# A change to a kernel

A Trainium2 kernel in raw Bass. Each change is traced through the code before it is run; then its result is given, and at the end why.

## The inputs

From the reference program:

~~~python
D_MODEL = 1024
BATCH = 1
SEQ = 512
DEPTH = 2
DEC_BATCH = 8
DEC_SEQ = 1
PAST_LEN = 2048
PAGE_SIZE = 128
EPS = 1e-6
N_SUB = 3
MACARON_W = 0.5
D_FF = 2816
HG_HEADS = 8
HG_KEY = 128
HG_VAL = 128
HG_WIDTH = HG_HEADS * HG_VAL
HG_CHUNK = 64
SSM_HEADS = 16
SSM_HEAD_DIM = 64
SSM_INNER = SSM_HEADS * SSM_HEAD_DIM
SSM_GROUPS = 4
SSM_STATE = 128
SSM_CONV = 4
SSM_CONV_CH = SSM_INNER + 2 * SSM_GROUPS * SSM_STATE
SSM_CHUNK = 64
AB_SIZES = (HG_HEADS * HG_KEY, HG_HEADS * HG_KEY, HG_WIDTH, HG_WIDTH, SSM_INNER, SSM_CONV_CH, SSM_HEADS)
AB_IN = sum(AB_SIZES)
AB_OUT = HG_WIDTH + SSM_INNER
MLA_HEADS = 16
MLA_Q_RANK = 512
MLA_KV_RANK = 256
MLA_NOPE = 128
MLA_ROPE = 64
MLA_V = 128
MLA_SCALE = (MLA_NOPE + MLA_ROPE) ** -0.5
ROPE_THETA = 10000.0
Q_BLOCK = 128
kernel_name = "hgrn2_ssd_mla_macaron_adaln_step"
F32 = jnp.float32
~~~

The reference program's inputs, by name, type and shape:

~~~text
x_prompt: float32 [1, 512, 1024]
x_sample: float32 [8, 1, 1024]
c_prompt: float32 [1, 1024]
c_sample: float32 [8, 1024]
state_hgrn: float32 [8, 8, 128, 128]
state_ssm: float32 [8, 16, 128, 64]
state_conv: float32 [8, 3, 2048]
cache_ckv: float32 [160, 128, 256]
cache_kpe: float32 [160, 128, 64]
page_table: int32 [8, 16]
ada_w: float32 [2, 1024, 9216]
ada_b: float32 [2, 9216]
norm_pre: float32 [2, 3, 1024]
norm_post: float32 [2, 3, 1024]
ffn_wg: float32 [2, 2, 1024, 2816]
ffn_wu: float32 [2, 2, 1024, 2816]
ffn_wd: float32 [2, 2, 2816, 1024]
w_in_ab: float32 [1024, 7184]
w_out_ab: float32 [2048, 1024]
hg_lb_logits: float32 [3, 1024]
hg_norm: float32 [1024]
ssm_conv_w: float32 [4, 2048]
ssm_conv_b: float32 [2048]
ssm_dt_bias: float32 [16]
ssm_a_log: float32 [16]
ssm_d: float32 [16]
ssm_norm: float32 [1024]
mla_w_dq: float32 [1024, 512]
mla_g_q: float32 [512]
mla_w_uq: float32 [512, 3072]
mla_w_dkv: float32 [1024, 320]
mla_g_kv: float32 [256]
mla_w_uk: float32 [256, 16, 128]
mla_w_uv: float32 [256, 16, 128]
mla_w_o: float32 [2048, 1024]
~~~

## The kernel

This version passes the check below. Parts that the changes do not touch are left out, as marked.

~~~python
from contextlib import ExitStack
import numpy as np
import concourse.bass as bass
from concourse import mybir
F32 = mybir.dt.float32
I32 = mybir.dt.int32
ALU = mybir.AluOpType
ACT = mybir.ActivationFunctionType
AX_X = mybir.AxisListType.X
P = 128
D = 1024
DC = D // P
NP_ = 512
NB = 8
T = NP_ + NB
HT = T // 2
FC = 2816 // P
NSEQ = 1 + NB
NMOD = 3 * DC
EPS = 1e-6
CH = 128
NCH = NP_ // CH
LEVELS = (64, 32, 16, 8, 4, 2, 1)
HG = 8
SG_ = 4
GH = 4
HD = 64
MH = 16
RC = 2
ROPE = 64
# ... lines 31 to 36 stand in the diff
_at = 0
# ... lines 38 to 42 left out
def constants():
# ... lines 44 to 59 left out
    half = ROPE // 2
# ... lines 61 to 68 left out
    own = np.full((16, NB, NB), NEG)
# ... lines 70 to 75 left out
    return t, masks
# ... lines 77 to 83 stand in the diff
            if sub != 1:
                LOADS["up", s] = n
# ... lines 86 to 102 left out
def build_program(nc, A, O):
    ctx = ExitStack()
    with ctx:
        def sb(name, shape, dt=F32):
            return ctx.enter_context(nc.sbuf_tensor(name, shape, dt))
        def sem(name):
            return ctx.enter_context(nc.semaphore(name))
        PS = ctx.enter_context(nc.psum_tensor("PS", [P, 8, 512], F32))
        CT = sb("consts", [P, N_CONST])
        MSK = sb("level_masks", [P, len(LEVELS), P], I32)
        X = sb("residual", [P, DC, T])
        H = sb("hidden", [P, DC, T])
        Y = sb("sub_out", [P, DC, T])
        R = sb("inv_rms", [P, T])
        MOD = sb("modulation", [P, NMOD, NSEQ])
        AM = sb("pre_scale", [P, DC, NSEQ])
        GM = sb("post_scale", [P, DC, NSEQ])
# ... lines 120 to 130 stand in the diff
        IDENT, ONES = const("ident"), const("ones")
        class Arena:
            def __init__(self, t, start=0):
                self.t, self.at = t, start
            def take(self, *shape, rows=P):
                n = int(np.prod(shape))
                ap = self.t[0:rows, self.at:self.at + n]
                self.at += n
                assert self.at <= self.t.shape[1], self.at
                if len(shape) == 1:
                    return ap
                names = "abcd"[:len(shape)]
                return ap.rearrange(f"p ({' '.join(names)}) -> p {' '.join(names)}",
                                    **{k: v for k, v in zip(names, shape)})
        ar = Arena(BIG)
        GU = ar.take(FC, T)
        SILU = ar.take(2, T)
        ar = Arena(BIG)
# ... lines 149 to 168 left out
        yar = Arena(Y[:].rearrange("p a b -> p (a b)"))
# ... lines 170 to 172 left out
        ar = Arena(BIG, mix0)
# ... lines 174 to 206 left out
        yar = Arena(Y[:].rearrange("p a b -> p (a b)"))
# ... lines 208 to 211 left out
        ar = Arena(BIG, mix0)
# ... lines 213 to 215 left out
        KPE = ar.take(T)
        QL = ar.take(RC, MH, NB)
        QPS = ar.take(MH, NB, rows=ROPE)
# ... lines 219 to 231 left out
        SNB = ar.take(2, 4)
# ... lines 233 to 254 stand in the diff
        sums_ready = sem("sums_ready")
# ... lines 256 to 259 left out
        gu_ready = sem("gu_ready")
        silu_ready = sem("silu_ready")
        gu_taken = sem("gu_taken")
        y_ready = sem("y_ready")
# ... lines 264 to 270 stand in the diff
        h_exp = sem("h_exp")
# ... lines 272 to 301 left out
        g_proj = sem("g_proj")
# ... lines 303 to 338 left out
        m_proj = sem("m_proj")
# ... lines 340 to 354 left out
        p_k = sem("p_k")
# ... lines 356 to 360 left out
        p_pt = sem("p_pt")
# ... lines 362 to 369 stand in the diff
        b_ex = sem("b_ex")
        b_pn = sem("b_pn")
        b_pt = sem("b_pt")
        b_ptc = sem("b_ptc")
        b_o = sem("b_o")
# ... lines 375 to 377 left out
        def fencer(eng):
            state = [0]
            def fence():
                state[0] += 1
                eng.drain().then_inc(stage_done, 1)
                eng.wait_ge(stage_done, 3 * state[0])
            return fence
        def pair(bank, cols=HT, rows=P):
# ... lines 386 to 388 left out
        def apart(eng):
            eng.sem_inc(wait_passed, 1)
        def w_ready(pe, base, i, jj):
            slot = (base + jj) % 2
            pe.wait_ge(w_arrived[slot], i * 16 + 16 * ((base + jj) // 2 + 1))
            return slot
        @block.sync
        def _(sp):
            sp.dma_start(CT[:, :], A["const"]).then_inc(const_in, 16)
            sp.dma_start(MSK[:, :, :], A["masks"]).then_inc(const_in, 16)
            sp.dma_start(X[:, :, :], A["x"]).then_inc(const_in, 16)
            sp.dma_start(CS[:, :, :], A["c"]).then_inc(const_in, 16)
            sp.dma_start(ADB[:, :, :], A["ada_b"]).then_inc(const_in, 16)
            sp.dma_start(NPRE[:, :, :], A["norm_pre"]).then_inc(const_in, 16)
            sp.dma_start(NPOST[:, :, :], A["norm_post"]).then_inc(const_in, 16)
            sp.dma_start(TABLE[:, :], A["page_table"]).then_inc(const_in, 16)
            def load(base, i, jj, tiles, src):
                slot = (base + jj) % 2
                sp.wait_ge(w_free, i * 2 + (base + jj + 1))
                sp.dma_start(W[:, slot, 0:tiles * P], src).then_inc(w_arrived[slot], 16)
# ... lines 409 to 413 left out
            def down(s, src, tiles, first):
                base = LOADS["down", s]
# ... lines 416 to 421 stand in the diff
                if layer == 0:
                    with sp.Fori(0, HG) as h:
# ... lines 424 to 429 left out
                else:
                    base = LOADS["latent"]
                    load(base, 0, 0, 16, A["mla_dq"][0])
                    load(base, 0, 1, 16, A["mla_dq"][1])
                    load(base, 0, 2, 24, A["mla_dkv"])
# ... lines 435 to 448 stand in the diff
                ffn_up(layer * 3 + 2, layer * 2 + 1)
                down(layer * 3 + 2, A["ffn_wd"], FC, (layer * 2 + 1) * DC)
        @block.gpsimd
# ... lines 452 to 465 stand in the diff
            with pool.Fori(0, HG) as h:
                pool.wait_ge(h_done, h + 1)
                apart(pool)
                pool.dma_start(S0, A["state_hgrn"][h]).then_inc(s_loaded, 16)
                pool.wait_ge(h_s, h + 1)
                apart(pool)
                pool.dma_start(O["hgrn_prompt"][h], ST[:, NCH - 1, :]).then_inc(out_stored, 16)
                pool.wait_ge(s_new, h + 1)
                apart(pool)
# ... lines 475 to 481 stand in the diff
                pool.wait_ge(g_done, g + 1)
                apart(pool)
                pool.dma_start(STC, A["state_conv"][g]).then_inc(st_in, 16)
                pool.dma_start(SM0, A["state_ssm"][g]).then_inc(st_in, 16)
# ... lines 486 to 495 left out
                apart(pool)
# ... lines 497 to 513 stand in the diff
        @block.tensor
        def _(pe):
            fence = fencer(pe)
            pe.sem_inc(w_free, 2)
# ... lines 518 to 524 left out
            def tiles(slot, first, n):
# ... lines 526 to 540 stand in the diff
                product(0, [ONES] * DC, rows_of(Y, DC)).then_inc(sums_ready, 1)
# ... lines 542 to 545 left out
            def ffn_up(s, n):
                base = LOADS["up", s]
                with pe.Fori(0, FC // 2) as i:
                    for jj in range(2):
                        slot = w_ready(pe, base, i, jj)
                        pe.wait_ge(gu_taken, i * 2 + (n * FC + jj + 1))
# ... lines 552 to 559 stand in the diff
                with pe.Fori(0, DC // 2) as i:
                    for jj in range(2):
# ... lines 562 to 569 stand in the diff
                with pe.Fori(0, HG) as h:
                    pe.wait_ge(h_done, h + 1)
# ... lines 572 to 579 stand in the diff
                    for c in range(NCH):
                        for k in range(DC):
                            pe.matmul(PS[:, 6, c * P:(c + 1) * P], H[:, k, c * CH:(c + 1) * CH], wi[k],
                                      start=(k == 0), stop=(k == DC - 1))
# ... lines 584 to 591 stand in the diff
                                         const("sel", NB)[:, b * P:(b + 1) * P], VS, start=True, stop=True)
# ... lines 593 to 597 left out
                    for n in range(1 + len(LEVELS)):
# ... lines 599 to 601 left out
                        for c in range(NCH):
                            cc = slice(c * CH, (c + 1) * CH)
# ... lines 604 to 615 left out
                    for c in range(NCH):
                        cc = slice(c * CH, (c + 1) * CH)
# ... lines 618 to 629 left out
            def ssm():
                fence()
                pe.wait_ge(g_in, 80)
                product(0, [DTW[:, k, :] for k in range(DC)], rows_of(H, DC), rows=16).then_inc(d_pe, 1)
# ... lines 634 to 637 left out
                pe.transpose(PS[0:NB, 3, 0:16], DT[:, NP_:T], IDENT[0:16, 0:16]).then_inc(d_pe, 1)
                fence()
                with pe.Fori(0, SG_) as g:
                    pe.wait_ge(g_done, g + 1)
# ... lines 642 to 656 stand in the diff
                        for x in range(2):
# ... lines 658 to 672 left out
                    for c in range(NCH):
                        cc = slice(c * CH, (c + 1) * CH)
# ... lines 675 to 688 left out
                    for j in range(GH):
                        lo = (j % 2) * HD
                        for c in range(NCH):
                            cc = slice(c * CH, (c + 1) * CH)
# ... lines 693 to 707 left out
            def mla():
                base = LOADS["latent"]
                for c in range(4):
# ... lines 711 to 724 stand in the diff
                product(0, [ONES] * 2, rows_of(QN, 2)).then_inc(m_ss, 1)
                product(2, [const("perm")], [QR]).then_inc(m_perm, 1)
# ... lines 727 to 731 left out
                def head_pair(i, jj):
                    n = i * 2 + jj
                    slot = w_ready(pe, LOADS["pairs"], i, jj)
                    pe.wait_ge(p_oc, n * 2 + 2)
                    for c in range(3):
                        product(2 * c, tiles(slot, 4 * ((c + 2) % 3), 4), rows_of(CQ, 4)).then_inc(p_q, 1)
                    pe.wait_ge(p_qc, n * 3 + 3)
                    product(0, [const("perm")], [QR]).then_inc(p_perm, 1)
# ... lines 740 to 753 left out
                    for hh in range(2):
                        for k in range(RC):
# ... lines 756 to 763 stand in the diff
                    pe.wait_ge(p_vc, n + 1)
# ... lines 765 to 772 left out
                    for hh in range(2):
# ... lines 774 to 780 left out
                        for kb in range(4):
# ... lines 782 to 819 stand in the diff
                    for k in range(RC):
                        last = pe.matmul(PS[:, 0, hh * NB:(hh + 1) * NB], W[:, slot, (k * 8 + hh) * P:(k * 8 + hh + 1) * P],
# ... lines 822 to 824 left out
                pe.sem_inc(w_free, 1)
                slot = w_ready(pe, LOADS["uv"], 0, 1)
# ... lines 827 to 832 left out
                pe.sem_inc(w_free, 1)
# ... lines 834 to 841 stand in the diff
                    ssm()
# ... lines 843 to 851 left out
        def _(act):
# ... lines 853 to 856 left out
            def pre_norm(s):
                for c in range(DC):
                    act.activation(Y[:, c, :], X[:, c, :], ACT.Square).then_inc(pre_sq, 1)
                root(2 * s + 1)
                for c in range(DC):
                    act.wait_ge(xr_ready, s * DC + c + 1)
                    act.activation(H[:, c, 0:NP_], H[:, c, 0:NP_], ACT.Identity, bias=MOD[:, c, 0:1],
                                   scale=AM[:, c, 0:1])
# ... lines 865 to 868 left out
            def ffn_up(n):
# ... lines 870 to 881 stand in the diff
            def hgrn():
                act.wait_ge(lb_exp, 1)
                act.activation(LB, LB, ACT.Exp).then_inc(lb_exp, 1)
                fence()
# ... lines 886 to 893 stand in the diff
                    act.activation(BB, FG[:, 0:NP_], ACT.Ln).then_inc(h_lf, 1)
                    act.wait_ge(h_d, h * 9 + 1)
                    act.activation(EB, BB, ACT.Exp).then_inc(h_ex, 1)
                    act.wait_ge(h_d, h * 9 + 2)
                    act.activation(KD, KD, ACT.Exp).then_inc(h_ex, 1)
                    for n in range(len(LEVELS)):
                        act.wait_ge(h_d, h * 9 + (3 + n))
                        act.activation(DL[:, n, :], DL[:, n, :], ACT.Exp).then_inc(h_ex, 1)
                    act.wait_ge(h_kt, h + 1)
                    act.activation(KDT.rearrange("p a b -> p (a b)"), PS[:, 4, :], ACT.Copy).then_inc(h_kdt, 1)
# ... lines 904 to 909 left out
                    act.activation(R[:, :], R[:, :], ACT.Exp, scale=-0.5).then_inc(h_r, 1)
                fence()
            def ssm():
# ... lines 913 to 915 left out
                act.activation(SMS[:, 2:3], SMS[:, 1:2], ACT.Exp).then_inc(d_act, 1)
# ... lines 917 to 923 left out
                with act.Fori(0, SG_) as g:
# ... lines 925 to 936 stand in the diff
                    act.wait_ge(g_xt, g + 1)
                    act.activation(EA.rearrange("p a b -> p (a b)"), PS[:, 7, 256:256 + GH * NB], ACT.Exp)
                    act.wait_ge(g_bc, g + 1)
                    for j in range(GH):
                        act.activation(CEX[:, j, :], PS[:, j, :], ACT.Exp).then_inc(g_bcx, 1)
                    act.wait_ge(g_wl, g + 1)
                    act.activation(WL.rearrange("p a b -> p (a b)"), WL.rearrange("p a b -> p (a b)"), ACT.Exp)
                    act.activation(EL.rearrange("p a b -> p (a b)"), EL.rearrange("p a b -> p (a b)"),
                                   ACT.Exp).then_inc(g_wle, 1)
                    for j in range(GH):
                        act.wait_ge(g_seg, g * 4 + (j + 1))
                        act.activation(SEG[:, j, :], SEG[:, j, :], ACT.Exp).then_inc(g_sege, 1)
# ... lines 949 to 955 left out
                    act.activation(R[:, :], R[:, :], ACT.Exp, scale=-0.5).then_inc(g_r, 1)
                fence()
# ... lines 958 to 963 stand in the diff
                    act.wait_ge(m_proj, 5 + c)
# ... lines 965 to 970 stand in the diff
                    act.activation(R[:, :], R[:, :], ACT.Sqrt).then_inc(m_root, 1)
# ... lines 972 to 974 left out
                with act.Fori(0, MH // 4) as i:
                    for jj in range(2):
                        n = i * 2 + jj
                        for c in range(3):
                            act.wait_ge(p_q, n * 3 + (c + 1))
                            dst = QR if c == 0 else QN[:, c - 1, :]
                            act.activation(two(dst), pair(2 * c), ACT.Copy).then_inc(p_qc, 1)
                        act.wait_ge(p_v, n + 1)
# ... lines 983 to 988 stand in the diff
                                nk = (qb + 1) * P
                                act.wait_ge(p_mx, n * 8 + (hh * 4 + qb + 1))
                                act.activation(PR[:, hh, qb, 0:nk], PS[:, 4 * hh + qb, 0:nk], ACT.Exp,
                                               bias=SNB[:, hh, qb:qb + 1], scale=SCALE,
                                               accum_out=SRS[:, hh, qb:qb + 1]).then_inc(p_pr, 1)
                        for hh in range(2):
# ... lines 995 to 997 left out
                            for kb in range(4):
                                last = act.activation(PTR[:, kb, 0:NP_ - kb * P], PS[:, 4 * hh + kb, 0:NP_ - kb * P],
                                                      ACT.Copy)
                            last.then_inc(p_ptc, 1)
# ... lines 1002 to 1017 stand in the diff
                    act.activation(OC[:, 8 * n:8 * n + 8, NP_:T],
                                   PS[:, n, 0:8 * NB].rearrange("p (a b) -> p a b", a=8), ACT.Copy)
                fence()
# ... lines 1021 to 1028 stand in the diff
                    ssm()
# ... lines 1030 to 1035 left out
        @block.vector
# ... lines 1037 to 1043 stand in the diff
            dve.sem_inc(h_done, 1)
            dve.sem_inc(h_ptk, 4)
            def bcast(ap, axis, n):
                ap = ap.unsqueeze(axis)
                shape = list(ap.shape)
# ... lines 1049 to 1059 stand in the diff
                ts(two(R[:, :]), pair(0), 1.0 / width, EPS, ALU.mult, ALU.add).then_inc(var_ready, 1)
# ... lines 1061 to 1313 left out
            def mla():
# ... lines 1315 to 1334 left out
                with dve.Fori(0, MH // 4) as i:
                    for jj in range(2):
# ... lines 1337 to 1356 left out
                        for hh in range(2):
                            for qb in range(4):
                                nk = (qb + 1) * P
                                dve.wait_ge(p_pr, n * 8 + (hh * 4 + qb + 1))
                                dve.reciprocal(SRI[:, hh, qb:qb + 1], SRS[:, hh, qb:qb + 1])
                                dve.drain()
# ... lines 1363 to 1392 stand in the diff
                tt(two(TMP), pair(bank), two(const("sin")), ALU.mult)
                tt(dst, QR, const("cos"), ALU.mult)
                dve.drain()
                return tt(dst, dst, TMP, ALU.add)
            dve.wait_ge(const_in, 128)
# ... lines 1398 to 1405 stand in the diff
                    ssm()
                elif s == 4:
# ... lines 1408 to 1414 stand in the diff
def _lay_out(v):
    cat = np.concatenate
    c = np.ascontiguousarray
    out = {}
    out["const"], out["masks"] = constants()
# ... lines 1420 to 1426 stand in the diff
    g, u = (v[n].reshape(4, DC, P, FC, P).transpose(0, 3, 2, 1, 4).reshape(4 * FC, P, DC * P)
# ... lines 1428 to 1435 left out
    cc = _tiled(w[:, 6656:7168], DC, SG_)
    out["w_hgrn"] = np.stack([cat([q, f], axis=2), cat([i, gate], axis=2)], axis=1).reshape(2 * HG, P, 2 * DC * P)
    out["w_ssm"] = np.stack([cat([xs[0::2], xs[1::2], b], axis=2), cat([cc, z[0::2], z[1::2]], axis=2)],
                            axis=1).reshape(2 * SG_, P, 3 * DC * P)
# ... lines 1440 to 1449 left out
        return cat([xs, bc], axis=2).transpose(1, 3, 2, 0)
# ... lines 1451 to 1468 left out
    out["mla_uv"] = v["mla_w_uv"].reshape(RC, P, 2, 8 * P).transpose(2, 1, 0, 3).reshape(2, P, 16 * P)
    out["mla_wo"] = _tiled(v["mla_w_o"], 16, DC).reshape(DC, P, 16 * P)
# ... lines 1471 to 1479 stand in the diff
_OUTS = {"y": (P, DC, T), "hgrn_prompt": (HG, P, P), "hgrn_sample": (HG, P, NB, P),
         "ssm_prompt": (SG_, P, GH, HD), "ssm_sample": (SG_, P, NB, GH, HD),
         "conv_prompt": (SG_, P, 4, 3), "conv_sample": (SG_, P, 4, 3, NB), "ckv": (P, RC, T), "kpe": (ROPE, T)}
def kernel(**inputs):
# ... lines 1484 to 1488 left out
    A = {n: nc.dram_tensor(f"in_{n}", a.shape, _mybir.dt.from_np(a.dtype), kind="ExternalInput").ap()
# ... lines 1490 to 1495 left out
    ckv = o["ckv"].transpose(2, 1, 0).reshape(T, RC * P)
    kpe = o["kpe"].T
    def rows(a):
# ... lines 1499 to 1508 left out
~~~

## The check

Each version is built for the chip and then run in the instruction-level simulator with its race detector on. The run must end, and the outputs must be finite and agree with the reference within bounds. A version can fail by a data race, a semaphore race, a deadlock, NaN or inf, wrong values, a read of memory that it has not written, or a refusal by the build. The simulator fills memory that was never written with NaN and refuses most reads of bytes that still belong to an earlier tile.

## Change 1, to the kernel above

~~~diff
--- before.py
+++ after.py
@@ -31,6 +31,7 @@
 PAGE = 128
 NPAGE = 16
 PAST = PAGE * NPAGE
+PAGE_W = 4 * PAGE + 64
 SCALE = float((128 + 64) ** -0.5)
 NEG = -1e30
 _COLS = {}
@@ -77,7 +78,8 @@
 WS = 24
 LOADS = {}
 def _plan():
-    n = 0
+    LOADS["mod"] = 0
+    n = NMOD // 3
     for layer in range(2):
         for sub in range(3):
             s = layer * 3 + sub
@@ -120,11 +122,11 @@
         CS = sb("silu_c", [P, DC, NSEQ])
         CE = sb("exp_c", [P, DC, NSEQ])
         W = sb("weight_ring", [P, 2, WS * P])
-        AD = sb("ada_ring", [P, 4, DC * P])
+        AD = sb("ada_chunks", [P, 3 * DC * P])
         ADB = sb("ada_bias", [P, 6, NMOD])
         NPRE = sb("norm_pre", [P, 6, DC])
         NPOST = sb("norm_post", [P, 6, DC])
-        BIG = sb("arena", [P, 22400])
+        BIG = sb("arena", [P, 23600])
         def const(name, rows=P):
             a0, a1 = _COLS[name]
             return CT[0:rows, a0:a1]
@@ -233,22 +235,24 @@
         SRS = ar.take(2, 4)
         SRI = ar.take(2, 4)
         ar = Arena(BIG, mla0)
-        KT = ar.take(RC, PAST)
-        KN_ = ar.take(NPAGE, RC * P)
         QLB = ar.take(RC, MH)
-        QPB = ar.take(MH, rows=ROPE)
+        QPB = ar.take(2, MH)
+        RDG = ar.take(MH, rows=MH)
         PTD = ar.take(NPAGE + 1, MH)
-        DST = ar.take(8, rows=MH)
+        DST = ar.take(12, rows=MH)
+        PD = ar.take(PAST + NB, rows=MH)
         har = Arena(H[:].rearrange("p a b -> p (a b)"))
-        KPT = har.take(PAST, rows=ROPE)
-        PD = har.take(PAST + NB, rows=MH)
+        yar = Arena(Y[:].rearrange("p a b -> p (a b)"))
+        PAGES = [[ar.take(PAGE_W) for _ in range(NPAGE)],
+                 [har.take(PAGE_W) for _ in range(7)] + [yar.take(PAGE_W) for _ in range(7)]
+                 + [ar.take(PAGE_W) for _ in range(2)]]
         TABLE = sb("page_table", [1, NB * NPAGE], I32)
         stage_done = sem("stage_done")
         const_in = sem("const_in")
         wait_passed = sem("wait_passed")
         w_arrived = [sem("w_arrived0"), sem("w_arrived1")]
         w_free = sem("w_free")
-        ada_arrived = [sem(f"ada_arrived{c}") for c in range(4)]
+        ada_arrived = sem("ada_arrived")
         mod_ready = sem("mod_ready")
         mod_taken = sem("mod_taken")
         pre_sq = sem("pre_sq")
@@ -264,7 +268,7 @@
         y_taken = sem("y_taken")
         out_stored = sem("out_stored")
         c_exp = sem("c_exp")
-        N_FENCES = 37
+        N_FENCES = 32
         vec_in = sem("vec_in")
         lb_exp = sem("lb_exp")
         h_proj = sem("h_proj")
@@ -362,8 +366,8 @@
         p_ptc = sem("p_ptc")
         p_o = sem("p_o")
         p_oc = sem("p_oc")
-        k_in = sem("k_in")
-        k_free = sem("k_free")
+        k_in = [sem("k_in0"), sem("k_in1")]
+        k_free = [sem("k_free0"), sem("k_free1")]
         b_q = sem("b_q")
         b_sc = sem("b_sc")
         b_mx = sem("b_mx")
@@ -416,6 +420,12 @@
                 with sp.Fori(0, DC // 2) as i:
                     for jj in range(2):
                         load(base, i, jj, tiles, src[i * 2 + (first + jj)])
+                        if s < 5:
+                            sp.wait_ge(mod_taken, i * 6 + ((s + 1) * NMOD + 3 * jj + 3))
+                            sp.dma_start(AD[:, :], A["ada_w"][i * 2 + ((s + 1) * 8 + jj)]).then_inc(ada_arrived, 16)
+            with sp.Fori(0, NMOD // 6) as i:
+                for jj in range(2):
+                    load(0, i, jj, 24, A["ada_w"][i * 2 + jj])
             for layer in range(2):
                 ffn_up(layer * 3, layer * 2)
                 down(layer * 3, A["ffn_wd"], FC, layer * 2 * DC)
@@ -435,14 +445,13 @@
                     with sp.Fori(0, MH // 4) as i:
                         for jj in range(2):
                             load(LOADS["pairs"], i, jj, 24, A["mla_pairs"][i * 2 + jj])
-                    with sp.Fori(0, NB) as b:
-                        sp.wait_ge(k_free, b + 1)
-                        for pg in range(NPAGE):
-                            page = sp.value_load(TABLE[0:1, bass.ds(b * NPAGE + pg, 1)], min_val=0,
-                                                 max_val=A["ckvT"].shape[0] - 1)
-                            sp.dma_start(KT[:, :, pg * PAGE:(pg + 1) * PAGE], A["ckvT"][page]).then_inc(k_in, 16)
-                            sp.dma_start(KN_[:, pg, :], A["ckv"][page]).then_inc(k_in, 16)
-                            sp.dma_start(KPT[:, pg * PAGE:(pg + 1) * PAGE], A["kpeT"][page]).then_inc(k_in, 16)
+                    with sp.Fori(0, NB // 2) as b:
+                        for bb in range(2):
+                            sp.wait_ge(k_free[bb], b + 1)
+                            for pg in range(NPAGE):
+                                page = sp.value_load(TABLE[0:1, bass.ds(b * (2 * NPAGE) + (bb * NPAGE + pg), 1)],
+                                                     min_val=0, max_val=A["pages"].shape[0] - 1)
+                                sp.dma_start(PAGES[bb][pg], A["pages"][page]).then_inc(k_in[bb], 16)
                     load(LOADS["uv"], 0, 0, 16, A["mla_uv"][0])
                     load(LOADS["uv"], 0, 1, 16, A["mla_uv"][1])
                     down(4, A["mla_wo"], 16, 0)
@@ -452,14 +461,6 @@
         def _(pool):
             pool.sem_inc(s_stored, 1)
             pool.sem_inc(st_ok, 1)
-            def ada(s):
-                with pool.Fori(0, NMOD // 4) as i:
-                    for c in range(4):
-                        pool.wait_ge(mod_taken, i * 4 + (s * NMOD + c + 1))
-                        apart(pool)
-                        pool.dma_start(AD[:, c, :], A["ada_w"][i * 4 + (s * NMOD + c)]).then_inc(ada_arrived[c], 16)
-            ada(0)
-            ada(1)
             pool.wait_ge(stage_done, 3 * 5)
             pool.dma_start(LB, A["lb_logits"]).then_inc(vec_in, 16)
             pool.dma_start(HVEC[:, 2, :], A["hg_norm"]).then_inc(vec_in, 16)
@@ -475,7 +476,7 @@
                 pool.dma_start(O["hgrn_sample"][h], S0).then_inc(out_stored, 16)
                 pool.wait_ge(out_stored, h * 32 + 32)
                 pool.sem_inc(s_stored, 1)
-            pool.wait_ge(stage_done, 3 * 9)
+            pool.wait_ge(stage_done, 3 * 8)
             for dst, name in ((CW, "conv_w"), (DSK, "ssm_d"), (SNW, "ssm_norm"), (DTW, "w_dt"), (SMS[:, 0:2], "ssm_small")):
                 pool.dma_start(dst, A[name]).then_inc(g_in, 16)
             with pool.Fori(0, SG_) as g:
@@ -497,17 +498,13 @@
                 pool.dma_start(O["ssm_sample"][g], SM0).then_inc(st_out, 16)
                 pool.wait_ge(st_out, g * 80 + 80)
                 pool.sem_inc(st_ok, 1)
-            ada(2)
-            ada(3)
-            pool.wait_ge(stage_done, 3 * 24)
+            pool.wait_ge(stage_done, 3 * 21)
             pool.dma_start(GQ, A["mla_gq"]).then_inc(m_cks, 16)
             pool.dma_start(GKV, A["mla_gkv"]).then_inc(m_cks, 16)
-            ada(4)
             pool.wait_ge(m_norm, 3)
             pool.dma_start(O["ckv"], CKV).then_inc(out_stored, 16)
             pool.dma_start(O["kpe"], KPE[0:ROPE, :]).then_inc(out_stored, 16)
             pool.wait_ge(out_stored, 32 * HG + 32)
-            ada(5)
             pool.wait_ge(stage_done, 3 * N_FENCES)
             pool.dma_start(O["y"], X[:, :, :]).then_inc(out_stored, 16)
             pool.wait_ge(out_stored, 32 * HG + 48)
@@ -526,15 +523,18 @@
                 return [W[:, slot, (first + k) * P:(first + k + 1) * P] for k in range(n)]
             def rows_of(buf, n):
                 return [buf[:, k, :] for k in range(n)]
-            def modulation(s):
-                with pe.Fori(0, NMOD // 4) as i:
-                    for c in range(4):
-                        pe.wait_ge(ada_arrived[c], i * 16 + (16 * 6 * s + 16))
-                        pe.wait_ge(mod_taken, i * 4 + (s * NMOD + c + 1))
-                        for k in range(DC):
-                            last = pe.matmul(PS[:, 4 + c, 0:NSEQ], AD[:, c, k * P:(k + 1) * P],
-                                             CS[:, k, :], start=(k == 0), stop=(k == DC - 1))
-                        last.then_inc(mod_ready, 1)
+            def mod_chunks(s, i, jj, tile):
+                for c in range(3):
+                    pe.wait_ge(mod_taken, i * 6 + (s * NMOD + 3 * jj + c + 1))
+                    for k in range(DC):
+                        last = pe.matmul(PS[:, 4 + c, 0:NSEQ], tile(c * DC + k), CS[:, k, :],
+                                         start=(k == 0), stop=(k == DC - 1))
+                    last.then_inc(mod_ready, 1)
+            def modulation():
+                with pe.Fori(0, NMOD // 6) as i:
+                    for jj in range(2):
+                        slot = w_ready(pe, LOADS["mod"], i, jj)
+                        mod_chunks(0, i, jj, lambda t: W[:, slot, t * P:(t + 1) * P])
                 fence()
             def pre_norm(s):
                 pe.wait_ge(pre_sq, DC * (s + 1))
@@ -552,8 +552,6 @@
                         product(4 * jj, tiles(slot, 0, DC), rows_of(H, DC))
                         last = product(4 * jj + 2, tiles(slot, DC, DC), rows_of(H, DC))
                         last.then_inc(gu_ready, 1)
-                        pe.wait_ge(gu_ready, i * 2 + (n * FC + jj + 1))
-                        pe.sem_inc(w_free, 1)
                 fence()
             def down(s, src, nk):
                 base = LOADS["down", s]
@@ -562,8 +560,9 @@
                         slot = w_ready(pe, base, i, jj)
                         pe.wait_ge(y_taken, i * 2 + (s * DC + jj + 1))
                         product(2 * jj, tiles(slot, 0, nk), rows_of(src, nk)).then_inc(y_ready, 1)
-                        pe.wait_ge(y_ready, i * 2 + (s * DC + jj + 1))
-                        pe.sem_inc(w_free, 1)
+                        if s < 5:
+                            pe.wait_ge(ada_arrived, i * 32 + (16 * (8 * s + jj + 1)))
+                            mod_chunks(s + 1, i, jj, lambda t: AD[:, t * P:(t + 1) * P])
                 fence()
             def hgrn():
                 fence()
@@ -572,8 +571,6 @@
                     slot = w_ready(pe, LOADS["hgrn"], h, 0)
                     product(0, tiles(slot, 0, DC), rows_of(H, DC)).then_inc(h_proj, 1)
                     product(2, tiles(slot, DC, DC), rows_of(H, DC)).then_inc(h_proj, 1)
-                    pe.wait_ge(h_proj, h * 4 + 2)
-                    pe.sem_inc(w_free, 1)
                     slot = w_ready(pe, LOADS["hgrn"], h, 1)
                     product(4, tiles(slot, DC, DC), rows_of(H, DC)).then_inc(h_proj, 1)
                     wi = tiles(slot, 0, DC)
@@ -584,8 +581,6 @@
                     for k in range(DC):
                         last = pe.matmul(PS[0:NB, 7, 0:P], H[:, k, NP_:T], wi[k], start=(k == 0), stop=(k == DC - 1))
                     last.then_inc(h_proj, 1)
-                    pe.wait_ge(h_proj, h * 4 + 4)
-                    pe.sem_inc(w_free, 1)
                     pe.wait_ge(h_v, h + 1)
                     for b in range(NB):
                         last = pe.matmul(PS[:, 6 + b // 4, (b % 4) * P:(b % 4 + 1) * P],
@@ -642,15 +637,11 @@
                     slot = w_ready(pe, LOADS["ssm"], g, 0)
                     for c in range(3):
                         product(2 * c, tiles(slot, c * DC, DC), rows_of(H, DC)).then_inc(g_proj, 1)
-                    pe.wait_ge(g_proj, g * 6 + 3)
-                    pe.sem_inc(w_free, 1)
                     slot = w_ready(pe, LOADS["ssm"], g, 1)
                     product(6, tiles(slot, 0, DC), rows_of(H, DC)).then_inc(g_proj, 1)
                     for c in range(2):
                         pe.wait_ge(g_raw, g * 4 + (c + 1))
                         product(2 * c, tiles(slot, (c + 1) * DC, DC), rows_of(H, DC)).then_inc(g_proj, 1)
-                    pe.wait_ge(g_proj, g * 6 + 6)
-                    pe.sem_inc(w_free, 1)
                     pe.wait_ge(g_x, g + 1)
                     pe.wait_ge(g_raw, g * 4 + 4)
                     for c in range(NCH):
@@ -711,14 +702,10 @@
                     if c % 2 == 0:
                         slot = w_ready(pe, base, 0, c // 2)
                     product(2 * c, tiles(slot, (c % 2) * DC, DC), rows_of(H, DC)).then_inc(m_proj, 1)
-                pe.wait_ge(m_proj, 4)
-                pe.sem_inc(w_free, 2)
                 slot = w_ready(pe, base, 0, 2)
                 for c in range(3):
                     pe.wait_ge(m_copy, c + 2)
                     product(2 * (c + 1), tiles(slot, c * DC, DC), rows_of(H, DC)).then_inc(m_proj, 1)
-                pe.wait_ge(m_proj, 7)
-                pe.sem_inc(w_free, 1)
                 product(0, [ONES] * 4, rows_of(Y[:, 4:8, :], 4)).then_inc(m_ss, 1)
                 pe.wait_ge(m_copy, 7)
                 pe.wait_ge(m_var, 1)
@@ -756,8 +743,6 @@
                             last = pe.matmul(PS[:, 4 + hh, :], uk[hh * 2 + k], CKV[:, k, 0:NP_],
                                              start=(k == 0), stop=(k == RC - 1))
                     last.then_inc(p_k, 1)
-                    pe.wait_ge(p_k, n + 1)
-                    pe.sem_inc(w_free, 1)
                     pe.wait_ge(p_kc, n + 1)
                     pe.wait_ge(p_qp, n + 1)
                     pe.wait_ge(p_qlt, n + 1)
@@ -782,38 +767,48 @@
                             last = pe.matmul(PS[:, 4 * hh, kb * P:NP_], VT[:, kb, hh, :], PTR[:, kb, 0:NP_ - kb * P],
                                              start=(kb == 0), stop=(kb == 3))
                         last.then_inc(p_o, 1)
-                with pe.Fori(0, MH // 4) as i:
-                    for jj in range(2):
-                        head_pair(i, jj)
-                fence()
-                pe.sem_inc(k_free, 1)
-                with pe.Fori(0, NB) as b:
+                def decode(b2, bb):
+                    b = b2 * 2 + bb
                     pe.wait_ge(b_q, b + 1)
-                    pe.wait_ge(k_in, b * (48 * NPAGE) + 48 * NPAGE)
+                    pe.wait_ge(k_in[bb], b2 * (16 * NPAGE) + 16 * NPAGE)
                     for kb in range(4):
-                        cc = slice(kb * 512, (kb + 1) * 512)
-                        for r in range(RC):
-                            pe.matmul(PS[0:MH, kb, :], QLB[:, r, :], KT[:, r, cc], start=(r == 0), stop=False)
-                        last = pe.matmul(PS[0:MH, kb, :], QPB, KPT[:, cc], start=False, stop=True)
+                        for pg in range(4 * kb, 4 * kb + 4):
+                            page = PAGES[bb][pg]
+                            out = PS[0:MH, kb, (pg % 4) * PAGE:(pg % 4 + 1) * PAGE]
+                            for r in range(RC):
+                                pe.matmul(out, QLB[:, r, :], page[:, r * PAGE:(r + 1) * PAGE],
+                                          start=(r == 0), stop=False)
+                            for half in range(2):
+                                last = pe.matmul(out[:, half * 64:half * 64 + 64], QPB[:, half, :],
+                                                 page[:, 4 * PAGE:4 * PAGE + 64], start=False, stop=(half == 1))
+                        last.then_inc(b_sc, 1)
                     for r in range(RC):
                         pe.matmul(PS[0:MH, 4, 0:NB], QLB[:, r, :], CKV[:, r, NP_:T], start=(r == 0), stop=False)
-                    pe.matmul(PS[0:MH, 4, 0:NB], QPB, KPE[0:ROPE, NP_:T], start=False, stop=True).then_inc(b_sc, 1)
+                    pe.matmul(PS[0:MH, 4, 0:NB], QPB[0:ROPE, 0, :], KPE[0:ROPE, NP_:T], start=False, stop=True)\
+                        .then_inc(b_sc, 1)
                     pe.wait_ge(b_pn, b + 1)
-                    apart(pe)
                     for pg in range(NPAGE):
-                        pe.transpose(PS[:, 5, pg * MH:(pg + 1) * MH], PD[:, pg * PAGE:(pg + 1) * PAGE],
-                                     IDENT[0:MH, 0:MH])
-                    pe.transpose(PS[0:NB, 6, 0:MH], PD[:, PAST:PAST + NB], IDENT[0:MH, 0:MH]).then_inc(b_pt, 1)
+                        pe.matmul(PS[:, 5, pg * MH:(pg + 1) * MH], PD[:, pg * PAGE:(pg + 1) * PAGE], RDG,
+                                  start=True, stop=True)
+                    pe.matmul(PS[0:NB, 6, 0:MH], PD[:, PAST:PAST + NB], RDG, start=True, stop=True).then_inc(b_pt, 1)
                     pe.wait_ge(b_ptc, b + 1)
                     for r in range(RC):
                         for pg in range(NPAGE):
-                            pe.matmul(PS[:, 7, r * MH:(r + 1) * MH], KN_[:, pg, r * P:(r + 1) * P], PTD[:, pg, :],
+                            pe.matmul(PS[:, 7, r * MH:(r + 1) * MH],
+                                      PAGES[bb][pg][:, (2 + r) * PAGE:(3 + r) * PAGE], PTD[:, pg, :],
                                       start=(pg == 0), stop=False)
                         last = pe.matmul(PS[:, 7, r * MH:(r + 1) * MH], CKVS[:, r, :], PTD[0:NB, NPAGE, :],
                                          start=False, stop=True)
                     last.then_inc(b_o, 1)
-                    pe.wait_ge(b_o, b + 1)
-                    pe.sem_inc(k_free, 1)
+                with pe.Fori(0, MH // 4) as i:
+                    for jj in range(2):
+                        head_pair(i, jj)
+                fence()
+                for bb in range(2):
+                    pe.sem_inc(k_free[bb], 1)
+                with pe.Fori(0, NB // 2) as b2:
+                    for bb in range(2):
+                        decode(b2, bb)
                 fence()
                 slot = w_ready(pe, LOADS["uv"], 0, 0)
                 for hh in range(8):
@@ -834,8 +829,8 @@
                 fence()
             pe.wait_ge(const_in, 128)
             pe.wait_ge(c_exp, 2)
+            modulation()
             for s in range(6):
-                modulation(s)
                 pre_norm(s)
                 if s == 1:
                     hgrn()
@@ -870,12 +865,14 @@
                 with act.Fori(0, FC // 2) as i:
                     for jj in range(2):
                         act.wait_ge(gu_ready, i * 2 + (n * FC + jj + 1))
+                        act.sem_inc(w_free, 1)
                         act.activation(two(SILU[:, jj, :]), pair(4 * jj), ACT.Silu).then_inc(silu_ready, 1)
                 fence()
             def down(s):
                 with act.Fori(0, DC // 2) as i:
                     for jj in range(2):
                         act.wait_ge(y_ready, i * 2 + (s * DC + jj + 1))
+                        act.sem_inc(w_free, 1)
                         act.activation(two(Y[:, i * 2 + jj, :]), pair(2 * jj), ACT.Copy)
                         act.activation(two(H[:, i * 2 + jj, :]), pair(2 * jj), ACT.Square).then_inc(y_taken, 1)
                 fence()
@@ -886,8 +883,11 @@
                 with act.Fori(0, HG) as h:
                     for n, dst in enumerate((E1, E2, E3)):
                         act.wait_ge(h_proj, h * 4 + (n + 1))
+                        if n == 1:
+                            act.sem_inc(w_free, 1)
                         act.activation(two(dst), pair(2 * n), ACT.Exp, scale=-1.0).then_inc(h_exp, 1)
                     act.wait_ge(h_proj, h * 4 + 4)
+                    act.sem_inc(w_free, 1)
                     act.activation(VV.rearrange("p a b -> p (a b)"), PS[:, 6, :], ACT.Copy)
                     act.activation(VS, PS[0:NB, 7, 0:P], ACT.Copy).then_inc(h_v, 1)
                     act.wait_ge(h_f, h + 1)
@@ -925,12 +925,16 @@
                     act.wait_ge(st_ok, g + 1)
                     for c in range(4):
                         act.wait_ge(g_proj, g * 6 + (c + 1))
+                        if c == 2:
+                            act.sem_inc(w_free, 1)
                         act.activation(two(XR[:, c, :]), pair(2 * c), ACT.Copy).then_inc(g_raw, 1)
                     act.wait_ge(g_conv, g + 1)
                     act.activation(EV.rearrange("p a b -> p (a b)"), CV.rearrange("p a b -> p (a b)"), ACT.Exp,
                                    scale=-1.0).then_inc(g_cexp, 1)
                     for z in range(2):
                         act.wait_ge(g_proj, g * 6 + (5 + z))
+                        if z == 1:
+                            act.sem_inc(w_free, 1)
                         act.activation(two(GZ[:, z, :]), pair(2 * z), ACT.Exp, scale=-1.0).then_inc(g_zexp, 1)
                     act.wait_ge(g_tr, g + 1)
                     act.activation(BTK.rearrange("p a b -> p (a b)"), PS[:, 6, :], ACT.Copy).then_inc(g_btk, 1)
@@ -958,6 +962,8 @@
             def mla():
                 for c in range(4):
                     act.wait_ge(m_proj, c + 1)
+                    if c % 2:
+                        act.sem_inc(w_free, 1)
                     act.activation(two(CQ[:, c, :]), pair(2 * c), ACT.Copy)
                     act.activation(two(Y[:, 4 + c, :]), pair(2 * c), ACT.Square).then_inc(m_copy, 1)
                 for c in range(RC):
@@ -965,6 +971,7 @@
                     act.activation(two(CKV[:, c, :]), pair(2 * c + 2), ACT.Copy)
                     act.activation(two(QN[:, c, :]), pair(2 * c + 2), ACT.Square).then_inc(m_copy, 1)
                 act.wait_ge(m_proj, 7)
+                act.sem_inc(w_free, 1)
                 act.activation(two(QR), pair(6), ACT.Copy).then_inc(m_copy, 1)
                 for n in range(2):
                     act.wait_ge(m_var, n + 1)
@@ -983,6 +990,7 @@
                         act.activation(VT.rearrange("p a b c -> p (a b c)").rearrange("p (a b) -> p a b", a=2),
                                        PS[:, 6:8, :], ACT.Copy).then_inc(p_vc, 1)
                         act.wait_ge(p_k, n + 1)
+                        act.sem_inc(w_free, 1)
                         act.activation(KN, PS[:, 4:6, :], ACT.Copy).then_inc(p_kc, 1)
                         for hh in range(2):
                             for qb in range(4):
@@ -1002,16 +1010,21 @@
                             act.wait_ge(p_o, n * 2 + (hh + 1))
                             act.activation(OC[:, n * 2 + hh, 0:NP_], PS[:, 4 * hh, :], ACT.Copy).then_inc(p_oc, 1)
                 fence()
-                with act.Fori(0, NB) as b:
-                    act.wait_ge(b_mx, b + 1)
-                    act.activation(PD[:, 0:PAST].rearrange("p (a b) -> p a b", a=4), PS[0:MH, 0:4, :], ACT.Exp,
-                                   bias=DST[:, 3:4], scale=SCALE, accum_out=DST[:, 4:5])
-                    act.activation(PD[:, PAST:PAST + NB], PS[0:MH, 4, 0:NB], ACT.Exp, bias=DST[:, 3:4], scale=SCALE,
-                                   accum_out=DST[:, 5:6])
-                    act.drain().then_inc(b_ex, 1)
-                    act.wait_ge(b_pt, b + 1)
-                    act.activation(PTD[:, 0:NPAGE, :].rearrange("p a b -> p (a b)"), PS[:, 5, 0:NPAGE * MH], ACT.Copy)
-                    act.activation(PTD[0:NB, NPAGE, :], PS[0:NB, 6, 0:MH], ACT.Copy).then_inc(b_ptc, 1)
+                with act.Fori(0, NB // 2) as b2:
+                    for bb in range(2):
+                        b = b2 * 2 + bb
+                        act.wait_ge(b_mx, b + 1)
+                        act.activation(PD[:, 0:PAST].rearrange("p (a b) -> p a b", a=4), PS[0:MH, 0:4, :], ACT.Exp,
+                                       bias=DST[:, 6:7], scale=SCALE, accum_out=DST[:, 7:8])
+                        act.activation(PD[:, PAST:PAST + NB], PD[:, PAST:PAST + NB], ACT.Exp, bias=DST[:, 6:7],
+                                       scale=SCALE, accum_out=DST[:, 8:9])
+                        act.drain().then_inc(b_ex, 1)
+                        act.wait_ge(b_pt, b + 1)
+                        act.activation(PTD[:, 0:NPAGE, :].rearrange("p a b -> p (a b)"), PS[:, 5, 0:NPAGE * MH],
+                                       ACT.Copy)
+                        act.activation(PTD[0:NB, NPAGE, :], PS[0:NB, 6, 0:MH], ACT.Copy).then_inc(b_ptc, 1)
+                        act.wait_ge(b_o, b + 1)
+                        act.sem_inc(k_free[bb], 1)
                 fence()
                 act.wait_ge(u_o, 2)
                 for n in range(2):
@@ -1021,8 +1034,8 @@
             act.wait_ge(const_in, 128)
             act.activation(CE[:, :, :].rearrange("p a b -> p (a b)"), CS[:, :, :].rearrange("p a b -> p (a b)"),
                            ACT.Exp, scale=-1.0).then_inc(c_exp, 1)
+            fence()
             for s in range(6):
-                fence()
                 pre_norm(s)
                 if s == 1:
                     hgrn()
@@ -1037,7 +1050,7 @@
         def _(dve):
             fence = fencer(dve)
             tt, ts, stt = dve.tensor_tensor, dve.tensor_scalar, dve.scalar_tensor_tensor
-            dve.sem_inc(mod_taken, 4)
+            dve.sem_inc(mod_taken, 3)
             dve.sem_inc(gu_taken, 2)
             dve.sem_inc(y_taken, 2)
             dve.sem_inc(p_oc, 2)
@@ -1049,11 +1062,13 @@
                 shape[axis] = n
                 return ap.to_broadcast(shape)
             def modulation(s):
-                with dve.Fori(0, NMOD // 4) as i:
-                    for c in range(4):
-                        dve.wait_ge(mod_ready, i * 4 + (s * NMOD + c + 1))
-                        ts(MOD[:, i * 4 + c, :], PS[:, 4 + c, 0:NSEQ], ADB[:, s, bass.ds(i * 4 + c, 1)], None,
+                with dve.Fori(0, NMOD // 6) as i:
+                    for c in range(6):
+                        dve.wait_ge(mod_ready, i * 6 + (s * NMOD + c + 1))
+                        ts(MOD[:, i * 6 + c, :], PS[:, 4 + c % 3, 0:NSEQ], ADB[:, s, bass.ds(i * 6 + c, 1)], None,
                            ALU.add).then_inc(mod_taken, 1)
+                        if s == 0 and c % 3 == 2:
+                            dve.sem_inc(w_free, 1)
                 fence()
             def inv_rms(q, width):
                 dve.wait_ge(sums_ready, q)
@@ -1363,30 +1378,35 @@
                                 ts(PR[:, hh, qb, 0:nk], PR[:, hh, qb, 0:nk], SRI[:, hh, qb:qb + 1], None, ALU.mult)\
                                     .then_inc(p_pn, 1)
                 fence()
+                dve.memset(QPB, 0.0)
+                dve.drain()
                 with dve.Fori(0, NB) as b:
                     dve.tensor_copy(QLB, QL[:, :, :, b])
-                    dve.tensor_copy(QPB, QPS[:, :, b])
+                    dve.tensor_copy(QPB[0:ROPE, 0, :], QPS[:, :, b])
+                    dve.tensor_copy(QPB[ROPE:P, 1, :], QPS[:, :, b])
                     dve.drain().then_inc(b_q, 1)
-                    dve.wait_ge(b_sc, b + 1)
-                    tt(PS[0:MH, 4, 0:NB], PS[0:MH, 4, 0:NB], const("own", MH)[:, bass.ds(b * NB, NB)], ALU.add)
-                    dve.tensor_reduce(DST[:, 0:1], PS[0:MH, 0:4, :], mybir.AxisListType.XY, ALU.max)
+                    for kb in range(4):
+                        dve.wait_ge(b_sc, b * 5 + (kb + 1))
+                        dve.reduce_max(DST[:, kb:kb + 1], PS[0:MH, kb, :], AX_X)
+                    dve.wait_ge(b_sc, b * 5 + 5)
+                    tt(PD[:, PAST:PAST + NB], PS[0:MH, 4, 0:NB], const("own", MH)[:, bass.ds(b * NB, NB)], ALU.add)
                     dve.drain()
-                    dve.reduce_max(DST[:, 1:2], PS[0:MH, 4, 0:NB], AX_X)
+                    dve.reduce_max(DST[:, 4:5], PD[:, PAST:PAST + NB], AX_X)
                     dve.drain()
-                    tt(DST[:, 2:3], DST[:, 0:1], DST[:, 1:2], ALU.max)
+                    dve.reduce_max(DST[:, 5:6], DST[:, 0:5], AX_X)
                     dve.drain()
-                    ts(DST[:, 3:4], DST[:, 2:3], -SCALE, None, ALU.mult).then_inc(b_mx, 1)
+                    ts(DST[:, 6:7], DST[:, 5:6], -SCALE, None, ALU.mult).then_inc(b_mx, 1)
                     dve.wait_ge(b_ex, b + 1)
-                    tt(DST[:, 6:7], DST[:, 4:5], DST[:, 5:6], ALU.add)
+                    tt(DST[:, 9:10], DST[:, 7:8], DST[:, 8:9], ALU.add)
                     dve.drain()
-                    dve.reciprocal(DST[:, 7:8], DST[:, 6:7])
+                    dve.reciprocal(DST[:, 10:11], DST[:, 9:10])
                     dve.drain()
-                    ts(PD, PD, DST[:, 7:8], None, ALU.mult)
-                    dve.drain().then_inc(b_pn, 1)
+                    ts(RDG, IDENT[0:MH, 0:MH], DST[:, 10:11], None, ALU.mult).then_inc(b_pn, 1)
                     dve.wait_ge(b_o, b + 1)
                     dve.tensor_copy(OL[:, :, :, b], PS[:, 7, 0:RC * MH].rearrange("p (a b) -> p a b", a=RC))
                     dve.drain().then_inc(b_oc, 1)
                 fence()
+                dve.wait_ge(out_stored, 32 * HG + 32)
                 fence()
             def rotate(dst):
                 bank = 2 if dst is KPE else 0
@@ -1398,8 +1418,8 @@
             dve.wait_ge(c_exp, 1)
             sigmoid(CE[:, :, :])
             tt(CS[:, :, :], CS[:, :, :], CE[:, :, :], ALU.mult).then_inc(c_exp, 1)
+            modulation(0)
             for s in range(6):
-                modulation(s)
                 pre_norm(s)
                 if s == 1:
                     hgrn()
@@ -1408,7 +1428,10 @@
                     mla()
                 else:
                     ffn_up((0, None, 1, 2, None, 3)[s])
-                fence()
+                if s < 5:
+                    modulation(s + 1)
+                else:
+                    fence()
                 post_norm(s)
 def _tiled(w, k, n):
     return w.reshape(k, P, n, P).transpose(2, 1, 0, 3)
@@ -1420,7 +1443,7 @@
     x = cat([v["x_prompt"][0], v["x_sample"][:, 0]])
     out["x"] = x.T.reshape(DC, P, T).transpose(1, 0, 2)
     out["c"] = cat([v["c_prompt"], v["c_sample"]]).T.reshape(DC, P, NSEQ).transpose(1, 0, 2)
-    out["ada_w"] = v["ada_w"].reshape(2, DC, P, 72, P).transpose(0, 3, 2, 1, 4).reshape(144, P, DC * P)
+    out["ada_w"] = v["ada_w"].reshape(2, DC, P, 24, 3, P).transpose(0, 3, 2, 4, 1, 5).reshape(48, P, 3 * DC * P)
     out["ada_b"] = v["ada_b"].reshape(6, NMOD, P).transpose(2, 0, 1)
     out["norm_pre"] = v["norm_pre"].reshape(6, DC, P).transpose(2, 0, 1)
     out["norm_post"] = v["norm_post"].reshape(6, DC, P).transpose(2, 0, 1)
@@ -1471,9 +1494,9 @@
     out["mla_gq"] = v["mla_g_q"].reshape(4, P).T
     out["mla_gkv"] = v["mla_g_kv"].reshape(RC, P).T
     n_phys = v["cache_ckv"].shape[0]
-    out["ckv"] = v["cache_ckv"]
-    out["ckvT"] = v["cache_ckv"].reshape(n_phys, PAGE, RC, P).transpose(0, 3, 2, 1)
-    out["kpeT"] = v["cache_kpe"].transpose(0, 2, 1)
+    latent_t = v["cache_ckv"].reshape(n_phys, PAGE, RC, P).transpose(0, 3, 2, 1).reshape(n_phys, P, RC * PAGE)
+    rope_t = v["cache_kpe"].reshape(n_phys, 2, 64, ROPE).transpose(0, 1, 3, 2).reshape(n_phys, P, 64)
+    out["pages"] = cat([latent_t, v["cache_ckv"], rope_t], axis=2)
     out["page_table"] = v["page_table"].reshape(1, -1)
     shapes = {"mla_dq": (2, P, 16 * P), "mla_dkv": (P, 24 * P)}
     return {n: c(a).reshape(shapes.get(n, a.shape)) for n, a in out.items()}
~~~

### Trace

1. Hunks in order.
- `PAGE_W` is 4*128+64 = 576. `_plan` starts with 8 "mod" loads.
- `AD` becomes one [P, 3072] buffer, and `BIG` grows to 23600.
- The decode buffers move: `QPB` (2, MH), `RDG`, a wider `DST`, `PD` in the arena, and two `PAGES` sets over BIG, H and Y.
- `ada_arrived` becomes one semaphore. `k_free` and `k_in` become pairs. `N_FENCES` goes 37 to 32.
- SP issues the ada loads and the page loads. Pool loses `ada`, and its stage waits become 8 and 21.
- PE runs modulation chunks inside `down`, on banks 4 to 6.
- `w_free` increments move from PE to ACT, and to DVE for s=0.
- Decode uses page-wise scores, five `b_sc` per request, and a diagonal product in place of transposes.
- DVE follows each sub-layer but the last with `modulation(s + 1)` and adds `dve.wait_ge(out_stored, 32 * HG + 32)`.
- The host layouts of `ada_w` and `pages` change.

2. Fence counts. Printed and implied fences give: mod 1, then s=0 pre 2, up 3, down 4, post 5. Then pre 6, hgrn 7 and 8, ssm 9 to 11, down 12, post 13. s=2 ends at 17 and s=3 at 21. mla takes four, s=4 ends at 28 and s=5 at 32. Pool's 5, 8, 21 and 32 land where 5, 9, 24 and 37 did. The final X store waits on the last fence, so a fence closes `post_norm`; dropping ACT's loop-head fence leaves X ordered before `pre_norm`.

3. Weight ring. "mod" is 8 loads, an even shift, so every later slot parity holds. Load n waits `w_free` at n+1 with a prefill of 2, which means load n-2 is freed.
- Mod loads are freed by DVE at c=2 and c=5 after `mod_ready`, so PE has finished reading.
- hgrn frees at h_proj 2 and 4; ssm at g_proj 3 and 6; latent at m_proj 2, 4 and 7; pairs at p_k.
- Each matches the last product reading that slot.
Can increments from different engines meet one wait? DVE's frees end before a fence, ACT's frees follow it, and PE's uv frees lie between fences. PE's prefill precedes `mod_ready` in program order. No mixed wait appears.

4. Modulation in `down`. Chunk m waits `mod_taken` ≥ 24s+m+1 with a prefill of 3, so chunk m-3 has been read from its bank. For s+1=1, i=0, jj=0 the waits are 25, 26, 27. At i=3, jj=1 they are 24+18+3+1..3 = 46..48. SP's load of `AD` waits i*6+24(s+1)+3jj+3: 27 first, which is the prefill plus all 24 earlier, and 48 last. `ada_arrived` is awaited at 16(8s+2i+jj+1), one DMA in flight. Is there a cycle? SP loads weight j, then ada j, which needs only group j-1; PE needs weight j then ada j. No cycle. `down` uses banks 0 to 3, the chunks use 4 to 6, so ACT and DVE are apart. MOD is rewritten while `down` runs. `GM` exists as a separate buffer, but whether `post_norm` reads MOD is in the left-out DVE lines.

5. Page layout. Columns 0..255 are latent by r and token, 256..511 the natural cache (`(2 + r) * PAGE`), 512..575 rope with partition = half*64+dim. `QPB[0:ROPE, 0]` and `QPB[ROPE:P, 1]` select halves, and the memset zeros the rest before the first read. The DVE copy from partition 0 to 64 starts on quadrants. The Trainium skill's rule on differing quadrants concerns two SBUF inputs, and this copy has one.

6. Written bits. The skill's PSUM page says a starting matmul clears bits across the bank. In bank kb, page 4kb+1 starts only after page 4kb has all its accumulations, so only bits of finished columns are cleared. Both rope halves add to columns whose bits r=0 set. Only half 1 has stop; by the same page last_mm has no effect. Transposes by `RDG` are lhsT [16,128] against [16,16], output [128,16], complete single matmuls; the tail is [8,16]. The factor 1/sum is on the diagonal. Values agree.

7. Decode semaphores. `b_sc`: four banks plus the tail is 5 per request; DVE waits 5b+1..5b+5, 36..40 last. DVE reads bank kb while PE writes kb+1. ACT exponentiates after `b_mx`, in place for the tail, which DVE drained. `b_ex` comes from a drain. `RDG`, `QLB` and `PD` are rewritten only after `b_o`. `k_free[bb]` is 1 from PE after the fence, then ACT adds one after `b_o`. `k_in[bb]` is awaited at 256*b2+256, all sixteen pages. b2=3 gives 1024.

8. Space. The seven pages in H take 4032 of 4160 columns, likewise in Y. In BIG the decode part is 32+32+16+272+12+2056+9216+1152 = 12788, so `mla0` must be at most 10812; its value is left out. SBUF grows by 4800-4096 = 704 bytes; the printed buffers come near 190,000 bytes, plus constants, below about 208 KiB. H and Y pages begin after the head-pair fence, when projections are over, and `down` writes them only after the decode fence.

9. What did the removed `ada` calls order? `ada(5)` followed Pool's wait on the CKV store; the new DVE wait on `out_stored` 288 before the last mla fence replaces that before GU is rewritten. hgrn's last store precedes the `g_in` loads, which PE awaits at 80. The remaining one is `ada(2)`, which followed `pool.wait_ge(st_out, g * 80 + 80)` for g=3. ACT's `st_ok` wait at g=3 needs only 4, not 5. Then s=2 `ffn_up` writes GU and SILU over columns 0..12479 of BIG. Whether the stored ssm buffers lie there, and whether DVE's left-out ssm part awaits the last stores, is unseen. No printed line closes it, and no printed line shows the overlap.

10. Weighing. Counts, layouts, banks and fences agree. The open place is the last ssm stores against the next GU, which would be a data race if neither layout nor a left-out wait covers it. That the similar mla case is covered shows nothing certain for this one. The riskiest new access that closes is the page load into H and Y, closed by the fence before `pe.sem_inc(k_free[bb], 1)`. The forecast leans to a pass, with a data race as the alternative.

Verdict before the run: it passes the check (chance of passing: 60 in 100).

### Result

The version passed the check.

## Why change 1 passed

A near version failed with a data race:

~~~text
PsumBankConflict: PSUM bank conflict (core 0): PE WRITE(PS) and the earlier PE WRITE(PS) both use PSUM bank 0, partitions 0-31, and nothing orders them: the earlier instruction is PE instruction #7324 and engine PE is only synchronized with PE instructions through #7321. PSUM collision: two Tensor Engine matmuls from different row tiles (stationary operands at SBUF partitions 0 and 64, tiling mode 64x32) write the same PSUM bank quadrant (partitions 0-15 and 0-15) without ordering. The PE array runs different row tiles of one tiling mode concurrently; on trn2 this is NRT error 1004 (PSUM_COLLISION) at 4 or more fp32 columns per matmul and silently wrong sums at 1-2 columns.
[cut]
~~~

From that version to this one (the hunks that bear on the fault; one other is left out):

~~~diff
--- before.py
+++ after.py
@@ -237,5 +237,5 @@
         ar = Arena(BIG, mla0)
         QLB = ar.take(RC, MH)
-        QPB = ar.take(MH)
+        QPB = ar.take(2, MH)
         RDG = ar.take(MH, rows=MH)
         PTD = ar.take(NPAGE + 1, MH)
@@ -780,11 +780,10 @@
                                           start=(r == 0), stop=False)
                             for half in range(2):
-                                rows = slice(half * ROPE, (half + 1) * ROPE)
-                                last = pe.matmul(out[:, half * 64:half * 64 + 64], QPB[rows, :],
-                                                 page[rows, 4 * PAGE:4 * PAGE + 64], start=False, stop=(half == 1))
+                                last = pe.matmul(out[:, half * 64:half * 64 + 64], QPB[:, half, :],
+                                                 page[:, 4 * PAGE:4 * PAGE + 64], start=False, stop=(half == 1))
                         last.then_inc(b_sc, 1)
                     for r in range(RC):
                         pe.matmul(PS[0:MH, 4, 0:NB], QLB[:, r, :], CKV[:, r, NP_:T], start=(r == 0), stop=False)
-                    pe.matmul(PS[0:MH, 4, 0:NB], QPB[0:ROPE, :], KPE[0:ROPE, NP_:T], start=False, stop=True)\
+                    pe.matmul(PS[0:MH, 4, 0:NB], QPB[0:ROPE, 0, :], KPE[0:ROPE, NP_:T], start=False, stop=True)\
                         .then_inc(b_sc, 1)
                     pe.wait_ge(b_pn, b + 1)
@@ -1380,8 +1379,10 @@
                                     .then_inc(p_pn, 1)
                 fence()
+                dve.memset(QPB, 0.0)
+                dve.drain()
                 with dve.Fori(0, NB) as b:
                     dve.tensor_copy(QLB, QL[:, :, :, b])
-                    dve.tensor_copy(QPB[0:ROPE, :], QPS[:, :, b])
-                    dve.tensor_copy(QPB[ROPE:P, :], QPS[:, :, b])
+                    dve.tensor_copy(QPB[0:ROPE, 0, :], QPS[:, :, b])
+                    dve.tensor_copy(QPB[ROPE:P, 1, :], QPS[:, :, b])
                     dve.drain().then_inc(b_q, 1)
                     for kb in range(4):
~~~

The decode scores could most easily have broken at the packed rope part. A page keeps rope tokens 0..63 on partitions 0..63 and 64..127 on partitions 64..127, and both halves add into one score bank.

The near version sliced the operands by `rows = slice(half * ROPE, (half + 1) * ROPE)`. The stationary operand then began at SBUF partition 0 or 64, giving two row tiles of mode 64x32. The message names exactly that: PE writes to bank 0, partitions 0-15, from row tiles at 0 and 64. Disjoint columns do not help. The PSUM page and the message both state the rule: different row tiles of one tiling mode must not write one bank quadrant unordered.

The passing version contracts over all 128 partitions with `QPB[:, half, :]` and `page[:, 4 * PAGE:4 * PAGE + 64]`, so no row tile at 64 remains in the decode scores. `dve.memset(QPB, 0.0)`, followed by a drain, zeros the opposite rows, and the copies fill only `QPB[0:ROPE, 0, :]` and `QPB[ROPE:P, 1, :]`. The other half's page rows therefore contribute zero. The one 64-row product left in the decode scores, with `QPB[0:ROPE, 0, :]` into bank 4, uses only the row tile at 0.

On a chip. No chip run of this version is shown, and a pass in the simulator leaves that open.

The trace in hindsight. Steps 5 and 6 come nearest: they establish the zeroed halves and the written bits, so the values hold. Neither asks which row tile each product occupies, and step 10 names the page load as the riskiest access, so the conflict this layout avoids was never examined. Recounted: 12788 arena columns, 704 added bytes, `b_sc` 36..40 and `k_in` 1024 all hold.

Step 9 rested on left-out ssm lines. The pass shows that the checker found no race between the last ssm stores and the next GU; which line or layout orders them is not printed. Step 8 left `mla0` open; the pass shows that the arena fits. Step 4's doubt about MOD and `post_norm` is settled for the checker too.

To carry over. When a product is split over partition halves to use packed data, check the start partition of each stationary operand against the PSUM bank and quadrant written: row tiles at 0 and 64 of one tiling mode into one bank quadrant need ordering even for disjoint columns. If full-height operands replace them, check that the opposite rows are zeroed before the first read.
